# A change to a kernel

A Trainium2 kernel in raw Bass. Each change is traced through the code before it is run; then its result is given, and at the end why.

## The inputs

From the reference program:

~~~python
D_MODEL = 1024
BATCH = 1
SEQ = 1024
DEPTH = 2
DEC_BATCH = 8
DEC_SEQ = 4
PAST_LEN = 256
PAGE_SIZE = 128
N_A_LAYERS = DEPTH // 2
N_B_LAYERS = DEPTH - N_A_LAYERS
SGU_CHUNK = 128
SGU_GROUPS = 8
SGU_GROUP_DIM = D_MODEL // SGU_GROUPS
N_HEADS = 16
HEAD_DIM = D_MODEL // N_HEADS
SB_BLOCK = 128
SB_BIAS_INIT = -8.0
D_FF = ((8 * D_MODEL // 3 + 255) // 256) * 256
NORM_EPS = 1e-6
kernel_name = 'yoco_sgu_stickbreaking_decode_step'
_drawn_inputs = setup_inputs
def setup_inputs(seed: int = 0) -> dict:
    key = jax.random.key(seed)
    ks = jax.random.split(key, 24)
    n_pages = PAST_LEN // PAGE_SIZE
    n_used = DEC_BATCH * n_pages
    n_phys = (n_used * 5) // 4
    def w(k, shape, fan_in):
        return jax.random.normal(k, shape, jnp.float32) * (fan_in ** -0.5)
    def gain(k, shape):
        return 1.0 + 0.02 * jax.random.normal(k, shape, jnp.float32)
    perm = jax.random.permutation(ks[4], n_phys)[:n_used]
    page_table = perm.reshape(DEC_BATCH, n_pages).astype(jnp.int32)
    return {
        'x_prompt': jax.random.normal(ks[0], (BATCH, SEQ, D_MODEL), jnp.float32),
        'x_sample': jax.random.normal(ks[1], (DEC_BATCH, DEC_SEQ, D_MODEL), jnp.float32),
        'cache_k': jax.random.normal(ks[2], (n_phys, PAGE_SIZE, N_HEADS, HEAD_DIM), jnp.float32),
        'cache_v': jax.random.normal(ks[3], (n_phys, PAGE_SIZE, N_HEADS, HEAD_DIM), jnp.float32),
        'page_table': page_table,
        'norm_mix_g': gain(ks[5], (DEPTH, D_MODEL)),
        'a_w_in': w(ks[6], (N_A_LAYERS, D_MODEL, 2 * D_MODEL), D_MODEL),
        'a_v_g': gain(ks[7], (N_A_LAYERS, D_MODEL)),
        'a_ws': w(ks[8], (N_A_LAYERS, SGU_GROUPS, SGU_CHUNK, SGU_CHUNK), SGU_CHUNK),
        'a_bs': 1.0 + 0.02 * jax.random.normal(ks[9], (N_A_LAYERS, SGU_GROUPS, SGU_CHUNK), jnp.float32),
        'a_w_out': w(ks[10], (N_A_LAYERS, D_MODEL, D_MODEL), D_MODEL),
        'kv_norm_g': gain(ks[11], (D_MODEL,)),
        'w_k': w(ks[12], (D_MODEL, D_MODEL), D_MODEL),
        'w_v': w(ks[13], (D_MODEL, D_MODEL), D_MODEL),
        'b_w_q': w(ks[14], (N_B_LAYERS, D_MODEL, D_MODEL), D_MODEL),
        'b_sb_bias': SB_BIAS_INIT + 0.1 * jax.random.normal(ks[21], (N_B_LAYERS, N_HEADS), jnp.float32),
        'b_w_o': w(ks[15], (N_B_LAYERS, D_MODEL, D_MODEL), D_MODEL),
        'norm_ffn_g': gain(ks[16], (DEPTH, D_MODEL)),
        'w_gate': w(ks[17], (DEPTH, D_MODEL, D_FF), D_MODEL),
        'w_up': w(ks[18], (DEPTH, D_MODEL, D_FF), D_MODEL),
        'w_down': w(ks[19], (DEPTH, D_FF, D_MODEL), D_FF),
        'norm_final_g': gain(ks[20], (D_MODEL,)),
    }
def setup_inputs(seed=0):
    import zlib
    import numpy as np
    out = dict(_drawn_inputs(seed))
    spreads = {}
    factors = {'cache_k': 6.479,
     'cache_v': 5.131,
     'a_v_g': 8.328,
     'a_bs': 4.701,
     'kv_norm_g': 7.724,
     'b_w_q': 4.004,
     'b_sb_bias': 8.0,
     'norm_ffn_g': 3.193,
     'norm_final_g': 8.565}
    for name, (base, spread) in spreads.items():
        noise = np.random.default_rng([zlib.crc32(name.encode()), seed]).standard_normal(out[name].shape)
        drawn = base * np.exp(spread * noise) if base else spread * noise
        out[name] = __import__('jax').numpy.asarray(drawn.astype(out[name].dtype))
    for name, factor in factors.items():
        out[name] = (out[name] * factor).astype(out[name].dtype)
    return out
~~~

## The kernel

This version passes the check below. Parts that the changes do not touch are left out, as marked.

~~~python
from contextlib import ExitStack
import concourse.bass as bass
from concourse import mybir
P = 128
F32 = mybir.dt.float32
F32R = mybir.dt.float32r
BF16 = mybir.dt.bfloat16
I32 = mybir.dt.int32
ALU = mybir.AluOpType
ACT = mybir.ActivationFunctionType
D = 1024
KT = D // P
SEQ = 1024
DB, DL = 8, 4
RS = DB * DL
R = SEQ + RS
RT = SEQ // P
NC = 3
CH = R // NC
HEADS, HD = 16, 64
PAIRS = HEADS // 2
DFF = 2816
FT = DFF // P
FG = FT // 2
PAST, PAGE = 256, 128
PAGES = PAST // PAGE
EPS = 1e-6
TB = 512
# ... lines 29 to 37 stand in the diff
T_KQV = T_FFN[0] + 4 * FG + 8 * FG
T_O = T_KQV + 3
T_FFN[1] = T_O + KT
# ... lines 41 to 51 left out
G_MIX0, G_MIX1, G_V, G_KV, G_FFN0, G_FFN1, G_FINAL = range(7)
# ... lines 53 to 56 left out
def freed_by():
    f = {}
    for n in range(KT):
# ... lines 60 to 68 stand in the diff
        for g in range(FG - 1):
            for n in range(4):
                f[q0 + 4 + 6 * g + n] = t0 + 4 + 12 * g + n + 1
            f[q0 + 8 + 6 * g] = f[q0 + 9 + 6 * g] = t0 + 4 + 12 * g + 12
        f[q0 + 6 * FG - 2] = f[q0 + 6 * FG - 1] = t0 + 12 * FG
    return f
FREED = freed_by()
STEPS = [(b, j, max(0, P * j - TB * b)) for b in (1, 0) for j in range((b + 1) * TB // P - 1, -1, -1)]
NS = len(STEPS)
FIRST = [s for s in range(NS) if s == 0 or STEPS[s - 1][0] != STEPS[s][0]]
# ... lines 79 to 94 left out
O_AT = 4
def aux_at(p, item, more=True):
# ... lines 97 to 100 left out
SC = DB * 2 * DL
def lagging(p, c, s, lag):
    if s >= lag:
        return (p, c, s - lag) if s - lag < NS else None
    return (p - 1, 1 - c, s - lag + NS) if not isinstance(p, int) or p > 0 else None
def yoco_step(nc, x_prompt, x_sample, cache_k, cache_v, page_table, norm_mix_g, a_w_in, a_v_g, a_ws, a_bs, a_w_out,
              kv_norm_g, w_k, w_v, b_w_q, b_sb_bias, b_w_o, norm_ffn_g, w_gate, w_up, w_down, norm_final_g,
              y_prompt, y_sample, k_prompt, v_prompt, k_sample, v_sample, sgu_v):
    ds = bass.ds
    n_phys = cache_k.shape[0]
    with ExitStack() as ctx:
        def sb(name, shape, dt=F32, where=ctx):
            return where.enter_context(nc.sbuf_tensor(name, shape, dt))
        def sem(name):
            return ctx.enter_context(nc.semaphore(name))
        with ExitStack() as in_h:
            o_back = sb("o_back", [P, 3, R], where=in_h)
        with ExitStack() as in_h:
            kq = sb("kq", [P, 2, 4, SEQ], F32R, in_h)
            k_s = sb("k_s", [P, 2, RS], where=in_h)
            q_s = sb("q_s", [P, RS], where=in_h)
        K_HI, K_LO, Q_HI, Q_LO = range(4)
        h = sb("h", [P, KT, R])
# ... lines 124 to 129 stand in the diff
        ident_b = sb("ident_b", [P, P], BF16)
        mask_b = sb("mask_b", [P, P], BF16)
        neg_ones = sb("neg_ones", [P, P])
# ... lines 133 to 135 left out
        gains = sb("gains", [P, 7 * KT])
        ones_col = sb("ones_col", [P, KT])
# ... lines 138 to 144 left out
        with ExitStack() as sgu:
# ... lines 146 to 158 left out
            r_v = sb("r_v", [P, R], where=sgu)
        far = ExitStack()
        in_hi = sb("in_hi", [P, KT, R], F32R, far)
        in_lo = sb("in_lo", [P, KT, R], F32R, far)
# ... lines 163 to 168 stand in the diff
            s_sp = s_a = s_fn
            s_bias = sb("s_bias", [1, DB, 2, DL], where=tail)
            s_mask = sb("s_mask", [RS, DB, 2, DL], where=tail)
            page_ids = sb("page_ids", [1, DB * PAGES], I32, tail)
        far.close()
        near.close()
        def ffn_tiles(n, where):
# ... lines 176 to 181 stand in the diff
            sp = sb("sp", [P, 2, 2, TB], where=att)
            sp_part = sb("sp_part", [P, 2, 2, TB], F32R, att)
            a_part = sb("a_part", [P, 2, 2, TB], F32R, att)
            zb = sb("zb", [P, 3, 2, TB], where=att)
# ... lines 186 to 198 left out
        FFN_TILES = (ffn0_tiles, ffn1_tiles)
        with ExitStack() as fin:
            y_t = sb("y_t", [P, KT, R], where=fin)
# ... lines 202 to 207 stand in the diff
        const_in = sem("const_in")
        gain_in = sem("gain_in")
        ws_in_s = sem("ws_in_s")
        x_in_s = [sem(f"x_in_s{i}") for i in range(RT + 1)]
        raw_in = [sem("raw_in0"), sem("raw_in1")]
        pool_const = sem("pool_const")
# ... lines 214 to 219 stand in the diff
        aux_out = sem("aux_out")
        sq_done = sem("sq_done")
        sq_added = sem("sq_added")
# ... lines 223 to 258 left out
        a_done = sem("a_done")
        a_split = sem("a_split")
# ... lines 261 to 266 left out
        chunk_done = sem("chunk_done")
# ... lines 268 to 286 left out
        y_out = sem("y_out")
        def chunks(ap):
# ... lines 289 to 302 stand in the diff
        ys2 = y_sample.rearrange("b l d -> (b l) d")
        sgu2 = sgu_v[0].rearrange("b l d -> (b l) d")
# ... lines 305 to 307 left out
        def _(sync):
            row = 0
            for g in (norm_mix_g, a_v_g, kv_norm_g, norm_ffn_g, norm_final_g):
                src = g.rearrange("l (k p) -> (l k) p", p=P) if len(g.shape) == 2 else g.rearrange("(k p) -> k p", p=P)
                sync.dma_start(gain_rows[row:row + src.shape[0], :], src).then_inc(gain_in, 16)
# ... lines 313 to 319 left out
            def load(q, src, par):
                if not isinstance(q, int) or q >= 2:
                    sync.wait_ge(w_ready, q - 1)
                dst = w_raw[:, par, :]
                if len(src.shape) == 3:
                    dst = dst.rearrange("p (k m) -> p k m", k=KT)
                sync.dma_start(dst, src).then_inc(raw_in[par], 16)
            load(Q_SGU, col_slab(w_in0, KT), 0)
            load(Q_SGU + 1, col_slab(w_in0, KT + 1), 1)
            sync.dma_start(bs_b[:].rearrange("p g t -> p (g t)"),
                           a_bs.rearrange("o g t -> o (g t)").to_broadcast([P, KT * P])).then_inc(const_in, 16)
            sync.dma_start(head_bias[:], b_sb_bias.to_broadcast([P, HEADS])).then_inc(const_in, 16)
# ... lines 332 to 335 left out
            with sync.Fori(1, KT // 2) as i:
                for c in range(2):
                    load(Q_SGU + 2 * i + c, col_slab(w_in0, KT + 2 * i + c), c)
            with sync.Fori(0, KT // 2) as i:
                for c in range(2):
                    load(Q_SGU + KT + 2 * i + c, col_slab(w_in0, 2 * i + c), c)
# ... lines 342 to 367 stand in the diff
            sync.wait_ge(ids_in, 16)
            def load_page(cache, p, n, dst, landed, used=None, value=None):
                page = sync.value_load(page_ids[0:1, n:n + 1], min_val=0, max_val=n_phys - 1)
                if used is not None:
                    sync.wait_ge(used, value)
                sync.dma_start(dst, cache[ds(page, 1), :, ds(p * P, P)].rearrange("o s n -> (o s) n"))\
                    .then_inc(landed, 16)
            def k_pages(p, rnd, turned=None):
                for n in range(PG * rnd, PG * rnd + PG):
                    load_page(ck2, p, n, k_page[:, n % (2 * PG), :], kp_in[rnd % 2],
                              aux_done if n == PG * rnd and turned is not None else None, turned)
            def v_pages(p, used=None):
                for n in range(DB * PAGES):
                    load_page(cv2, p, n, v_page[:, n, :], vp_in, s_pv if n == 0 and used is not None else None, used)
# ... lines 382 to 393 stand in the diff
                    sync.wait_ge(o_out, 2 * p)
# ... lines 395 to 413 stand in the diff
                if n >= 3:
                    sync.wait_ge(in_ready, 32 + n - 2)
                sync.dma_start(o_back[:, n % 3, :], o_dram[n]).then_inc(o_in[n % 3], 16)
            sync.wait_ge(z_done, NS * PAIRS)
            sync.wait_ge(s_scored, 4 * PAIRS)
            sync.wait_ge(in_ready, 32 + PAIRS - 1)
# ... lines 420 to 429 stand in the diff
            sync.wait_ge(y_out, 16 * (RT + 1))
        @block.gpsimd
        def _(pool):
            gp = nc.gpsimd
# ... lines 434 to 439 left out
            gp.memset(ws_s[:], 0.0).then_inc(pool_const, 1)
# ... lines 441 to 451 left out
            gp.tensor_copy(mask_b[:], scratch[:, 0:P]).then_inc(pool_const, 1)
            for n in range(2):
                pool.wait_ge(aux_out, X_LOAD + 2 + n)
                part = ws_t[:, 4 * n:4 * n + 4, :]
                gp.affine_select(out=part, in_=part, pattern=[[0, 4], [1, P]], compare_op=ALU.is_ge, fill=0.0,
                                 base=0, channel_multiplier=-1).then_inc(ws_masked, 1)
            def split(q, step, i, par, gain, scaled, ring=2, used=tile_done):
# ... lines 459 to 465 stand in the diff
                raw = w_raw[:, par, :].rearrange("p (k m) -> p k m", k=KT)
                hi, lo = (x.rearrange("p (k m) -> p k m", k=KT) for x in slot(q))
                if gain is None:
                    one = ones_col[:].unsqueeze(2).to_broadcast([P, KT, P])
                    gp.tensor_tensor(hi, raw, one, ALU.mult).then_inc(w_hi_done, 1)
                else:
                    g8 = gains[:, KT * gain:KT * gain + KT].unsqueeze(2).to_broadcast([P, KT, P])
                    gp.tensor_tensor(hi, raw, g8, ALU.mult).then_inc(w_hi_done, 1)
                    gp.tensor_tensor(raw, raw, g8, ALU.mult).then_inc(w_scaled, 1)
                    pool.wait_ge(w_scaled, scaled)
                pool.wait_ge(w_hi_done, at + 1)
                gp.tensor_tensor(lo, raw, as32(hi), ALU.subtract).then_inc(w_ready, 1)
            scaled = 0
# ... lines 479 to 488 left out
            scaled += 4
            for n in range(2):
                split(Q_WOUT + n, 0, 0, n, None, 0)
# ... lines 492 to 510 stand in the diff
                             fill=MASKED, base=0, channel_multiplier=-1).then_inc(s_mask_done, 1)
# ... lines 512 to 580 stand in the diff
            def bank_free(t):
                if not isinstance(t, int) or t >= 2:
# ... lines 583 to 590 stand in the diff
                        pe.wait_ge(in_ready, first_input + k + 1)
                    ks = slice(k * P, k * P + P)
                    for n, (w, x) in enumerate(((hi, source[0]), (hi, source[1]), (lo, source[0]))):
                        for c in range(NC):
                            last = mm(out[:, c, 0:CH], w[:, ks], x[:, k, c * CH:c * CH + CH],
                                      start=(k == 0 and n == 0), stop=(k == KT - 1 and n == 2))
                last.then_inc(tile_done, 1)
# ... lines 598 to 600 left out
            def row_sums(event):
                pe.wait_ge(sq_added, KT * (event + 1))
# ... lines 603 to 607 left out
            def to_rows(src, x, par):
                for rnd in range(3):
                    aux_free(x + rnd)
                    bank = aux[:, (par + rnd) % 2, :]
                    if rnd < 2:
                        for c in range(4):
                            at = (4 * rnd + c) * P
# ... lines 615 to 627 left out
            for r in range(RT):
                pe.wait_ge(x_in_s[r], 16)
                for n in range(2):
                    x = 3 + 2 * r + n
                    aux_free(x)
                    for c in range(4):
                        at = (4 * n + c) * P
# ... lines 635 to 680 left out
            def projections(t0, q0, first_input, source):
                project(t0, 0, q0, q0, first_input, source)
                project(t0 + 1, 1, q0 + 1, q0 + 1, source=source)
                with pe.Fori(1, KT // 2) as i:
                    for c in range(2):
                        project(t0 + 2 * i + c, c, q0 + 2 * i + c, q0 + c, source=source)
# ... lines 687 to 764 left out
            def values(p, c, s):
                b, j, c0 = STEPS[s]
# ... lines 767 to 769 left out
                first = s in FIRST
# ... lines 771 to 784 left out
            def sample_scores(p, c, rnd):
                pe.wait_ge(aux_out, aux_at(p, ("p", rnd), not isinstance(p, int) or p < PAIRS - 1) + 1)
                for i in range(PG):
                    b, j = divmod(PG * rnd + i, PAGES)
                    at = j * SC + b * 2 * DL
# ... lines 790 to 796 left out
            def x_turn(p, c, item, more):
                order = X_ORDER if more else [x for x in X_ORDER if x[0] == "p"]
                at = order.index(item)
                kind, r = item
                if at == 0:
                    pe.wait_ge(aux_out, X_ATT + NA * p)
                elif order[at - 1][0] == "c":
                    pe.wait_ge(chunk_out, 9 * p + order[at - 1][1] + 1)
                else:
# ... lines 806 to 814 stand in the diff
                        for m, (w, x) in enumerate(((hi, in_hi), (hi, in_lo), (lo, in_hi))):
                            last = mm(xb[:, 0:CW[chunk]], w[:, ks], x[:, k, cols],
                                      start=(k == 0 and m == 0), stop=(k == KT - 1 and m == 2), skip_group_check=True)
                    last.then_inc(chunk_done, 1)
# ... lines 819 to 823 left out
                else:
                    pe.wait_ge(chunk_out, 9 * p + (0 if kind == "k" else 6) + r + 1)
# ... lines 826 to 847 left out
            def sample_values(p, c, half):
# ... lines 849 to 852 left out
                for n in range(half * DB, half * DB + DB):
                    b, j = divmod(n, PAGES)
                    at = b * 2 * DL
# ... lines 856 to 859 left out
            def pair(p, c, more=True):
                for s in range(NS + (0 if more else 2)):
                    if s < NS:
                        scores(p, c, s)
                    if s in X1 and (more or X1[s][0] == "p"):
                        x_turn(p, c, X1[s], more)
                    if s == S_VALUES[1]:
                        sample_values(p, c, 1)
                    at = lagging(p, c, s, 1)
                    if at is not None:
                        take_later(*at)
                    if s in X2 and (more or X2[s][0] == "p"):
                        x_turn(p, c, X2[s], more)
                    sample(p, c, s)
                    if s == S_VALUES[0]:
                        sample_values(p, c, 0)
                    for lag, work in ((2, values), (1, carry)):
                        at = lagging(p, c, s, lag)
                        if at is not None:
                            work(*at)
            def rows_of_first(x, src, ready):
                pe.wait_ge(tile_out, ready)
                for rnd in range(3):
# ... lines 883 to 889 stand in the diff
                    rows_of_first(X_KV, k_first, T_KQV + 1)
            rows_of_first(X_KV + 3, scratch, T_KQV + 3)
            pe.wait_ge(s_mask_done, 3)
            pair(0, 0)
            with pe.Fori(0, (PAIRS - 2) // 2) as i:
                for c in range(2):
# ... lines 896 to 902 stand in the diff
            pe.wait_ge(sq_added, KT * 6)
            aux_free(X_FINAL)
# ... lines 905 to 909 left out
        def _(act):
            fn = nc.scalar.activation
            def squares(k, src, buf, src_sem, value):
                act.wait_ge(src_sem, value)
                if not isinstance(k, int) or k >= 2:
                    act.wait_ge(sq_added, k - 1)
                fn(buf, src, ACT.Square).then_inc(sq_done, 1)
            def rms(event):
                for c in range(NC):
                    x = X_NORM[event] + c
                    act.wait_ge(aux_done, x + 1)
                    fn(scratch[:, c * CH:c * CH + CH], aux[:, x % 2, 0:CH], ACT.Sqrt, bias=eps[:, 0:1],
                       scale=-1.0 / D).then_inc(aux_out, 1)
# ... lines 923 to 1131 left out
            def pair(p, c, more=True):
                act.wait_ge(bias_done, p + 1)
                for s in range(NS + (0 if more else 2)):
                    for lag, work in ((2, weights), (0, biased), (0, exp_part)):
                        at = lagging(p, c, s, lag) if lag or s < NS else None
                        if at is not None:
                            work(*at)
                        if s == V_SPLIT and work == weights:
                            v_high(p)
                    if more and s - 1 in CHUNK_STEP and CHUNK_STEP[s - 1] < 6:
                        k_high(p, c, CHUNK_STEP[s - 1])
                    if not more and s - O_AT in range(PAIRS - 1):
                        n = s - O_AT
                        act.wait_ge(o_in[n % 3], 16 * (n // 3 + 1))
                        act.wait_ge(chunk_done, 9 * (PAIRS - 1))
                        high(o_back[:, n % 3, :], n)
                    if s in X1 and X1[s][0] == "p":
                        turned(p, c, X1[s], more)
                    if s == S_LOG:
                        act.wait_ge(s_m, p + 1)
                        fn(s_fn[:], s_fn[:], ACT.Exp).then_inc(s_e, 1)
                        act.wait_ge(s_e, p + 1)
                        fn(s_fn[:], s_fn[:], ACT.Ln, bias=1.0).then_inc(s_l, 1)
                    if s == S_EXP:
                        act.wait_ge(s_c, p + 1)
                        fn(s_a[:].rearrange("p j n -> p (j n)"), zs, ACT.Exp).then_inc(s_ad, 1)
                    if s == OUT1:
                        crossed(p, 1)
                    if s == OUT0 and (not isinstance(p, int) or p > 0):
                        crossed(p - 1, 0)
                    if s < NS:
                        log_part(p, c, s)
                    if s in X2 and (more or X2[s][0] == "p"):
                        turned(p, c, X2[s], more)
# ... lines 1166 to 1207 left out
        def _(dve):
# ... lines 1209 to 1331 left out
            def capped(p, c, s):
                b, j, c0 = STEPS[s]
                dve.wait_ge(zb_done, NS * p + s + 1)
                if s >= 2 or not isinstance(p, int) or p > 0:
                    dve.wait_ge(sp_split, NS * p + s - 1)
                vec.tensor_scalar(sp[:, s % 2, :, c0:TB], zb[:, s % 3, :, c0:TB], SP_CAP, None, ALU.min)                    .then_inc(m_done, 1)
            def softplus(p, c, s):
                b, j, c0 = STEPS[s]
                z = sp[:, s % 2, :, c0:TB]
                dve.wait_ge(l_done, NS * p + s + 1)
                vec.tensor_tensor(z, zb[:, s % 3, :, c0:TB], z, ALU.max).then_inc(sp_done, 1)
            def softplus_split(p, c, s):
                b, j, c0 = STEPS[s]
                z = sp[:, s % 2, :, c0:TB]
                hi, lo = (sp_part[:, x, :, c0:TB] for x in range(2))
                if s > 0 and s - 1 in CARRY:
                    dve.wait_ge(carry_done, NCARRY * p + CARRY.index(s - 1) + 1)
                elif s > 0 or not isinstance(p, int) or p > 0:
                    dve.wait_ge(c_done, NS * p + s)
                dve.wait_ge(sp_done, NS * p + s + 1)
# ... lines 1352 to 1357 stand in the diff
                dve.wait_ge(c_done, NS * p + s + 1)
                vec.tensor_tensor(z, ps[:, 2:4, c0:TB], z, ALU.add).then_inc(t_done, 1)
            def chunk_evicted(p, c, r):
                n, chunk = divmod(r, NC)
                w = CW[chunk]
                dst = staged[:, chunk].rearrange("p c m -> p (c m)")[:, 0:w]
# ... lines 1364 to 1370 left out
                dve.wait_ge(chunk_done, 9 * p + r + 1)
                vec.tensor_tensor(dst, aux[:, 0, 0:w], r_row[:, CS[chunk]:CS[chunk] + w], ALU.mult).then_inc(chunk_out, 1)
            def k_low(p, c, r):
                n, chunk = divmod(r, NC)
                src = staged[:, chunk].rearrange("p c m -> p (c m)")
                cols = slice(CS[chunk], CS[chunk] + CP[chunk])
                dve.wait_ge(kq_hi, 6 * (p + 1) + r + 1)
                if chunk == 2:
                    if n == 0:
                        vec.tensor_copy(k_s[:, 1 - c, :], src[:, 2 * P:2 * P + RS]).then_inc(k_s_done, 1)
# ... lines 1381 to 1394 left out
            def sample_out(p):
                dve.wait_ge(s_pv, p + 1)
                for e in range(2):
                    rows = slice(HD * e, HD * e + HD)
                    src = aux[rows, 1, 3 * SC:4 * SC].rearrange("p (b c) -> p b c", b=DB)
# ... lines 1400 to 1402 left out
            def pair(p, c, more=True):
                if not isinstance(p, int) or p > 0:
                    dve.wait_ge(s_scored, 4 * p)
                vec.tensor_copy(pair_bias[:, c, :], head_bias[:, ds(2 * p, 2)]).then_inc(bias_done, 1)
                for e in range(2):
                    rows = slice(HD * e, HD * e + HD)
                    vec.tensor_scalar(q_blk[rows, :, DL * e:DL * e + DL],
                                      q_s[rows, :].rearrange("p (b l) -> p b l", b=DB), HD ** -0.5, None, ALU.mult)\
# ... lines 1411 to 1417 stand in the diff
                        softplus_split(*at)
                    if s == V_SPLIT:
# ... lines 1420 to 1425 stand in the diff
                        out(p, 1)
                    if s == S_CAP:
                        dve.wait_ge(s_scored, 4 * p + 4)
                        vec.tensor_scalar(s_fn[:].rearrange("p j n -> p (j n)"), zs, SP_CAP, None, ALU.min)\
                            .then_inc(s_m, 1)
                    if s == S_SOFT:
                        dve.wait_ge(s_l, p + 1)
                        vec.tensor_tensor(s_sp[:].rearrange("p j n -> p (j n)"), zs,
                                          s_fn[:].rearrange("p j n -> p (j n)"), ALU.max).then_inc(s_spd, 1)
                    if more and s - 2 in CHUNK_STEP and CHUNK_STEP[s - 2] < 6:
                        k_low(p, c, CHUNK_STEP[s - 2])
                    if more and s in CHUNK_STEP:
                        chunk_evicted(p, c, CHUNK_STEP[s])
                    if at is not None:
                        logits(*at)
                    if s == S_VALUES[1]:
                        sample_out(p)
                if not more:
                    out(p, 0)
# ... lines 1445 to 1497 left out
~~~

## The check

Each version is built for the chip and then run in the instruction-level simulator with its race detector on. The run must end, and the outputs must be finite and agree with the reference within bounds. A version can fail by a data race, a semaphore race, a deadlock, NaN or inf, wrong values, a read of memory that it has not written, or a refusal by the build. The simulator fills memory that was never written with NaN and refuses most reads of bytes that still belong to an earlier tile.

## Change 1, to the kernel above

~~~diff
--- before.py
+++ after.py
@@ -29,9 +29,18 @@
 SP_CAP = 40.0
 MASKED = -float(2 ** 100)
 Q_SGU, Q_WOUT = 0, 16
-Q_FFN = [24, 24 + 6 * FG + 24 + 8]
-Q_KQV = Q_FFN[0] + 6 * FG
-Q_O = Q_KQV + 3 * PAIRS
+Q_FFN = [24, 24 + 6 * FG]
+Q_END = Q_FFN[1] + 6 * FG
+R_O = 3 * PAIRS
+HALF = D // 2
+JOBS = ([(R_O + n // 2, n % 2) for n in range(12)] + [(n // 2, n % 2) for n in range(2 * R_O)]
+        + [(R_O + n // 2, n % 2) for n in range(12, 2 * KT)])
+NJ = len(JOBS)
+J_KQV = 12
+def kept_at(r):
+    if not isinstance(r, int) or r < R_O:
+        return r + J_KQV // 2
+    return JOBS.index((r, 0)) // 2
 T_SGU = 0
 T_WOUT = T_SGU + 3 * KT
 T_FFN = [T_WOUT + KT, 0]
@@ -60,9 +69,6 @@
         f[Q_SGU + n] = T_SGU + n + 1
         f[Q_SGU + KT + n] = T_SGU + tile_of_gate(n)[0] + 1
         f[Q_WOUT + n] = T_WOUT + n + 1
-        f[Q_O + n] = T_O + n + 1
-    for n in range(3 * PAIRS):
-        f[Q_KQV + n] = T_KQV + n + 1 if n < 3 else NC * (n - 3) + NC
     for q0, t0 in zip(Q_FFN, T_FFN):
         for n in range(4):
             f[q0 + n] = t0 + n + 1
@@ -124,6 +130,9 @@
         r_row = sb("r_row", [P, R])
         scratch = sb("scratch", [P, R])
         w_raw = sb("w_raw", [P, 2, D])
+        with ExitStack() as landed:
+            slab_hi = sb("slab_hi", [P, 2, D], where=landed)
+            slab_lo = sb("slab_lo", [P, 2, D], where=landed)
         w_hi = sb("w_hi", [P, 2, D], F32R)
         w_lo = sb("w_lo", [P, 2, D], F32R)
         ident = sb("ident", [P, P])
@@ -163,6 +172,10 @@
         with ExitStack() as tail:
             mix_sq = sb("mix_sq", [P, R], where=tail)
         with ExitStack() as tail:
+            pre_raw = sb("pre_raw", [P, HALF], where=tail)
+            pre_hi = sb("pre_hi", [P, HALF], F32R, tail)
+            pre_lo = sb("pre_lo", [P, HALF], F32R, tail)
+        with ExitStack() as tail:
             v_row = sb("v_row", [P, RT + 1, P], where=tail)
             q_blk = sb("q_blk", [P, DB, 2 * DL], where=tail)
             s_fn = sb("s_fn", [P, 3, SC], where=tail)
@@ -176,6 +189,9 @@
             return (sb(f"w_hi2_{n}", [P, 2, D], F32R, where), sb(f"w_lo2_{n}", [P, 2, D], F32R, where),
                     sb(f"hid_hi_{n}", [P, 2, 2, R], F32R, where), sb(f"hid_lo_{n}", [P, 2, 2, R], F32R, where),
                     sb(f"gate_{n}", [P, 2, R], where=where), sb(f"up_{n}", [P, 2, R], where=where))
+        with ExitStack() as landed:
+            slab_hi2 = sb("slab_hi2", [P, 2, D], where=landed)
+            slab_lo2 = sb("slab_lo2", [P, 2, D], where=landed)
         with ExitStack() as ffn0:
             ffn0_tiles = ffn_tiles(0, ffn0)
         with ExitStack() as att:
@@ -202,6 +218,8 @@
             y_row = sb("y_row", [P, RT, D], where=fin)
         h_dram = nc.dram_tensor("h_kept", (KT, P, R), F32, kind="Internal").ap()
         o_dram = nc.dram_tensor("o_kept", (PAIRS - 1, P, R), F32, kind="Internal").ap()
+        kept_hi = nc.dram_tensor("kept_hi", (NJ // 2, P, D), F32, kind="Internal").ap()
+        kept_lo = nc.dram_tensor("kept_lo", (NJ // 2, P, D), F32, kind="Internal").ap()
         ys_row = r_row[0:RS, 0:D]
         ps = ctx.enter_context(nc.psum_tensor("ps", [P, 6, TB], F32))
         aux = ctx.enter_context(nc.psum_tensor("aux", [P, 2, TB], F32))
@@ -214,6 +232,12 @@
         w_scaled = sem("w_scaled")
         w_hi_done = sem("w_hi_done")
         w_ready = sem("w_ready")
+        pre_in = sem("pre_in")
+        pre_hi_done = sem("pre_hi_done")
+        pre_scaled = sem("pre_scaled")
+        pre_ready = sem("pre_ready")
+        pre_out = sem("pre_out")
+        slab_in = [sem("slab_in0"), sem("slab_in1")]
         tile_done = sem("tile_done")
         tile_out = sem("tile_out")
         aux_done = sem("aux_done")
@@ -289,14 +313,20 @@
             return ap.rearrange("p (c j) -> p c j", c=NC)
         def slot(q):
             for q0, tiles in zip(Q_FFN, FFN_TILES):
-                if q0 <= q < q0 + 6 * FG and (q - q0) % 4 >= 2 or q == Q_KQV == q0 + 6 * FG:
+                if q0 <= q < q0 + 6 * FG and (q - q0) % 4 >= 2:
                     return tiles[0][:, (q - q0) % 2], tiles[1][:, (q - q0) % 2]
             return w_hi[:, q % 2], w_lo[:, q % 2]
+        def slab_slot(r):
+            if r < 2:
+                return FFN_TILES[0][0][:, r], FFN_TILES[0][1][:, r]
+            return w_hi[:, r % 2], w_lo[:, r % 2]
         def as32(ap):
             return ap.bitcast(F32)
         w_in0, w_out0 = a_w_in[0], a_w_out[0]
         col_slab = lambda w, n: w[:, ds(n * P, P)].rearrange("(k p) m -> p k m", p=P)
         row_slab = lambda w, n: w[ds(n * P, P), :]
+        half_slab = lambda w, n, half: (w[half * HALF:half * HALF + HALF, ds(n * P, P)]
+                                        .rearrange("(k p) m -> p k m", p=P))
         rows_of = lambda ap: ap.rearrange("(c p) m -> p c m", p=P)
         kp2, vp2 = (t[0].rearrange("s h d -> s (h d)") for t in (k_prompt, v_prompt))
         ks2, vs2 = (t.rearrange("b l h d -> (b l) (h d)") for t in (k_sample, v_sample))
@@ -342,26 +372,61 @@
             with sync.Fori(0, KT // 2) as i:
                 for c in range(2):
                     load(Q_WOUT + 2 * i + c, col_slab(w_out0, 2 * i + c), c)
-            def ffn_loads(layer):
-                q0, wg, wu, wd = Q_FFN[layer], w_gate[layer], w_up[layer], w_down[layer]
-                for n in range(4):
-                    load(q0 + n, col_slab(wu if n % 2 else wg, n // 2), n % 2)
-                with sync.Fori(0, FG - 1) as g:
-                    for n in range(4):
-                        load(q0 + 4 + 6 * g + n, col_slab(wu if n % 2 else wg, 2 * g + 2 + n // 2), n % 2)
-                    for n in range(2):
-                        load(q0 + 8 + 6 * g + n, row_slab(wd, 2 * g + n), n)
-                for n in range(2):
-                    load(q0 + 6 * FG - 2 + n, row_slab(wd, FT - 2 + n), n)
-            ffn_loads(0)
+            def ffn_load(layer, n, i=0, par=None):
+                q, wg, wu, wd = Q_FFN[layer] + n + 12 * i, w_gate[layer], w_up[layer], w_down[layer]
+                if n < 4:
+                    load(q, col_slab(wu if n % 2 else wg, n // 2), n % 2)
+                    return
+                g, m = divmod(n - 4, 6)
+                if m < 4 and n < 6 * FG - 2:
+                    load(q, col_slab(wu if m % 2 else wg, 4 * i + 2 * g + 2 + m // 2), n % 2)
+                else:
+                    load(q, row_slab(wd, 4 * i + (2 * g + m - 4 if n < 6 * FG - 2 else n - 6 * FG + FT)), n % 2)
             kqv = (w_k, b_w_q[0], w_v)
-            for n in range(3):
-                load(Q_KQV + n, col_slab(kqv[n], 0), n % 2)
+            def store_part(j, i=0):
+                at, half = j // 2 + 6 * i, j % 2
+                sync.wait_ge(pre_ready, j + 12 * i + 1)
+                for kept, part in ((kept_hi, pre_hi), (kept_lo, pre_lo)):
+                    dst = kept[ds(at, 1)].rearrange("o p d -> (o p) d")
+                    sync.dma_start(dst[:, half * HALF:half * HALF + HALF], as32(part[:])).then_inc(pre_out, 16)
+            def load_part(j, i=0):
+                r, half = JOBS[j]
+                src = half_slab(b_w_o[0], r - R_O, half) if r >= R_O else half_slab(kqv[r % 3], r // 3 + 2 * i, half)
+                sync.dma_start(pre_raw[:].rearrange("p (k m) -> p k m", k=KT // 2), src).then_inc(pre_in, 16)
+            for n in range(16):
+                ffn_load(0, n)
+                if n == 4:
+                    sync.wait_ge(sq_added, 3 * KT)
+                    load_part(0)
+                if n > 4:
+                    store_part(n - 5)
+                    load_part(n - 4)
+            with sync.Fori(0, (FG - 3) // 2) as i:
+                for c in range(12):
+                    ffn_load(0, 16 + c, i)
+                    store_part(J_KQV + c - 1, i)
+                    load_part(J_KQV + c, i)
+            for n in range(2):
+                ffn_load(0, 6 * FG - 2 + n)
+                for m in range(2):
+                    store_part(NJ - 5 + 2 * n + m)
+                    load_part(NJ - 4 + 2 * n + m)
+            store_part(NJ - 1)
+            sync.wait_ge(pre_out, 32 * NJ)
+            def slab(r, slot_r, par, used, value):
+                sync.wait_ge(used, value)
+                for landing, kept in zip((slab_hi2, slab_lo2) if slot_r < 2 else (slab_hi, slab_lo),
+                                         (kept_hi, kept_lo)):
+                    sync.dma_start(landing[:, slot_r % 2], kept[ds(kept_at(r), 1)].rearrange("o p d -> (o p) d"))\
+                        .then_inc(slab_in[par], 16)
+            for r in range(2):
+                slab(r, r, r, tile_done, FREED[Q_FFN[0] + 6 * FG - 4 + r])
             for n in range(KT):
                 sync.wait_ge(tile_out, T_KQV - KT + n + 1)
                 sync.dma_start(h_dram[n], h[:, n, :]).then_inc(h_kept, 16)
-            for n in range(2):
-                load(Q_KQV + 3 + n, col_slab(kqv[n], 1), (3 + n) % 2)
+            for r in (2, 3):
+                sync.wait_ge(slab_in[r % 2], 32)
+                slab(r, r, r % 2, tile_done, T_KQV)
             sync.wait_ge(tile_done, T_KQV)
             sync.wait_ge(sq_added, 4 * KT)
             sync.dma_start(page_ids[:], page_table.rearrange("(o b) n -> o (b n)", o=1)).then_inc(ids_in, 16)
@@ -382,12 +447,9 @@
             for rnd in range(2):
                 k_pages(0, rnd)
             v_pages(0)
-            def pair(p, c, k_slab=True, more=True):
-                q = Q_KQV + 3 * (p + 1)
-                par = (Q_KQV + 3 * (c + 1)) % 2
-                if more:
-                    load(q + 2, col_slab(w_v, p + 1), par)
-                    load(q + 3, col_slab(w_k, p + 2) if k_slab else col_slab(b_w_o[0], 0), 1 - par)
+            slab(4, 4, 0, tile_done, T_KQV + 3)
+            def pair(p, c, more=True):
+                r, r_of = 3 * p + 5, 3 * c + 5
                 for rnd in (2, 3):
                     k_pages(p, rnd, aux_at(p, ("p", rnd - 2), more) + 1)
                 if not isinstance(p, int) or p > 0:
@@ -395,19 +457,18 @@
                     sync.wait_ge(s_out, p)
                     sync.dma_start(o_dram[ds(p - 1, 1)].rearrange("o p r -> (o p) r"), o_t[:]).then_inc(o_kept, 16)
                 if more:
-                    load(q + 4, col_slab(b_w_q[0], p + 2) if k_slab else col_slab(b_w_o[0], 1), par)
+                    slab(r, r_of, r_of % 2, chunk_done, 9 * p + 3)
                     for rnd in (0, 1):
                         k_pages(p + 1, rnd, aux_at(p, ("p", rnd + 2)) + 1)
+                    for n in (1, 2):
+                        slab(r + n, r_of + n, (r_of + n) % 2, chunk_done, 9 * p + 3 + 3 * n)
                     v_pages(p + 1, p + 1)
             pair(0, 0)
             with sync.Fori(0, (PAIRS - 4) // 2) as i:
                 for c in range(2):
                     pair(2 * i + c + 1, 1 - c)
-            pair(PAIRS - 3, (PAIRS - 3) % 2)
-            pair(PAIRS - 2, (PAIRS - 2) % 2, k_slab=False)
-            pair(PAIRS - 1, (PAIRS - 1) % 2, more=False)
-            for n in range(2, 4):
-                load(Q_O + n, col_slab(b_w_o[0], n), n % 2)
+            for p in range(PAIRS - 3, PAIRS):
+                pair(p, p % 2, more=p < PAIRS - 1)
             sync.wait_ge(z_done, NS * (PAIRS - 1))
             for n in range(PAIRS - 1):
                 sync.wait_ge(o_kept, 16 * (n + 1))
@@ -420,10 +481,17 @@
             sync.wait_ge(h_kept, 16 * KT)
             for n in range(KT):
                 sync.dma_start(h[:, n, :], h_dram[n]).then_inc(h_back[n], 16)
-            with sync.Fori(2, KT // 2) as i:
-                for c in range(2):
-                    load(Q_O + 2 * i + c, col_slab(b_w_o[0], 2 * i + c), c)
-            ffn_loads(1)
+            for n in range(2):
+                ffn_load(1, n)
+            for n in range(2, KT):
+                slab(R_O + n, R_O + n, n % 2, tile_done, T_O + n - 1)
+            for n in range(2, 4):
+                ffn_load(1, n)
+            with sync.Fori(0, (FG - 1) // 2) as i:
+                for c in range(12):
+                    ffn_load(1, 4 + c, i)
+            for n in range(2):
+                ffn_load(1, 6 * FG - 2 + n)
             for c in range(Y_DVE):
                 sync.wait_ge(y_dve, c + 1)
                 sync.dma_start(y_prompt[0, c * P:c * P + P, :], y_row[:, c, :]).then_inc(y_out, 16)
@@ -459,7 +527,7 @@
                 at = q + step * i
                 half = at // 2 if isinstance(at, int) else q // 2 + (step // 2) * i
                 pool.wait_ge(raw_in[par], 16 * (half + 1))
-                if q >= 2:
+                if q >= 2 and ring is not None:
                     f = FREED[q - ring]
                     pool.wait_ge(used, f if isinstance(i, int) and i == 0
                                  else f + (FREED[q - ring + step] - f) * i)
@@ -492,19 +560,41 @@
             with pool.Fori(0, 3) as i:
                 for c in range(2):
                     split(Q_WOUT + 2 + c, 2, i, c, None, 0)
-            def ffn_splits(layer):
-                q0 = Q_FFN[layer]
-                for n in range(16):
-                    if n == 2:
-                        pool.wait_ge(tile_done, (T_WOUT, T_O)[layer] + KT)
-                    split(q0 + n, 0, 0, n % 2, None, 0, 2 if n < 2 else 4)
-                with pool.Fori(0, (FG - 3) // 2) as i:
-                    for c in range(12):
-                        split(q0 + 16 + c, 12, i, c % 2, None, 0, 4)
-                for n in range(16 + 6 * (FG - 3), 6 * FG):
-                    split(q0 + n, 0, 0, n % 2, None, 0, 4)
-            ffn_splits(0)
-            pool.wait_ge(sq_added, 3 * KT)
+            def job(j, i=0):
+                r, at = JOBS[j][0], j + 12 * i
+                first = (JOBS[j][1]) * KT // 2
+                pool.wait_ge(pre_in, 16 * (at + 1))
+                if j > 0:
+                    pool.wait_ge(pre_out, 32 * at)
+                raw, hi, lo = (x[:].rearrange("p (k m) -> p k m", k=KT // 2) for x in (pre_raw, pre_hi, pre_lo))
+                if r >= R_O:
+                    one = ones_col[:, 0:KT // 2].unsqueeze(2).to_broadcast([P, KT // 2, P])
+                    gp.tensor_tensor(hi, raw, one, ALU.mult).then_inc(pre_hi_done, 1)
+                    pool.wait_ge(pre_hi_done, at + 1)
+                else:
+                    g = KT * (G_MIX1 if r % 3 == 1 else G_KV) + first
+                    factor = gains[:, g:g + KT // 2].unsqueeze(2).to_broadcast([P, KT // 2, P])
+                    gp.tensor_tensor(hi, raw, factor, ALU.mult).then_inc(pre_hi_done, 1)
+                    gp.tensor_tensor(raw, raw, factor, ALU.mult).then_inc(pre_scaled, 1)
+                    pool.wait_ge(pre_hi_done, at + 1)
+                    pool.wait_ge(pre_scaled, at - J_KQV + 1)
+                gp.tensor_tensor(lo, raw, as32(hi), ALU.subtract).then_inc(pre_ready, 1)
+            q0 = Q_FFN[0]
+            for n in range(16):
+                if n == 2:
+                    pool.wait_ge(tile_done, T_WOUT + KT)
+                split(q0 + n, 0, 0, n % 2, None, 0, 2 if n < 2 else 4)
+                if n >= 4:
+                    job(n - 4)
+            with pool.Fori(0, (FG - 3) // 2) as i:
+                for c in range(12):
+                    split(q0 + 16 + c, 12, i, c % 2, None, 0, 4)
+                    job(J_KQV + c, i)
+            for n in range(2):
+                split(q0 + 6 * FG - 2 + n, 0, 0, n % 2, None, 0, 4)
+                for m in range(2):
+                    job(NJ - 4 + 2 * n + m)
+            pool.wait_ge(pre_out, 32 * NJ)
             gp.memset(s_mask[:], 0.0).then_inc(s_mask_done, 1)
             pool.wait_ge(s_mask_done, 1)
             gp.affine_select(out=s_mask[:], in_=s_mask[:], pattern=[[DL, DB], [0, 2], [1, DL]], compare_op=ALU.is_gt,
@@ -512,69 +602,21 @@
             pool.wait_ge(s_mask_done, 2)
             gp.affine_select(out=s_mask[:], in_=s_mask[:], pattern=[[-DL, DB], [0, 2], [0, DL]], compare_op=ALU.is_ge,
                              fill=MASKED, base=0, channel_multiplier=1).then_inc(s_mask_done, 1)
-            for n in range(2):
-                scaled += 1
-                split(Q_KQV + n, 0, 0, n, (G_KV, G_MIX1)[n], scaled, 4 if n == 0 else 2)
-            for n in range(2, 5):
-                scaled += 1
-                split(Q_KQV + n, 0, 0, n % 2, (G_KV, G_MIX1, G_KV)[n % 3], scaled, 4 if n == 2 else 2)
-            def split_part(part, i, at, gain, n_scaled, used):
-                q, half, par = at + 6 * i, at // 2 + 3 * i, at % 2
-                raw = w_raw[:, par, :].rearrange("p (k m) -> p k m", k=KT)
-                hi, lo = (x[:, par, :].rearrange("p (k m) -> p k m", k=KT) for x in (w_hi, w_lo))
-                if gain is None:
-                    factor = ones_col[:].unsqueeze(2).to_broadcast([P, KT, P])
-                else:
-                    factor = gains[:, KT * gain:KT * gain + KT].unsqueeze(2).to_broadcast([P, KT, P])
-                if part == 0:
-                    pool.wait_ge(raw_in[par], 16 * (half + 1))
-                    pool.wait_ge(chunk_done, used)
-                    gp.tensor_tensor(hi, raw, factor, ALU.mult).then_inc(w_hi_done, 1)
-                elif part == 1 and gain is not None:
-                    gp.tensor_tensor(raw, raw, factor, ALU.mult).then_inc(w_scaled, 1)
-                elif part == 2:
-                    if gain is not None:
-                        pool.wait_ge(w_scaled, n_scaled)
-                    pool.wait_ge(w_hi_done, q + 1)
-                    gp.tensor_tensor(lo, raw, as32(hi), ALU.subtract).then_inc(w_ready, 1)
-            def a_low(p, c, s):
-                b, j, c0 = STEPS[s]
-                pool.wait_ge(a_done, NS * p + s + 1)
-                gp.tensor_tensor(a_part[:, 1, :, c0:TB], zb[:, s % 3, :, c0:TB], as32(a_part[:, 0, :, c0:TB]),
-                                 ALU.subtract).then_inc(a_split, 1)
             def o_low(n):
                 pool.wait_ge(hi_done, 32 + n + 1)
                 gp.tensor_tensor(in_lo[:, n, :], o_back[:, n % 3, :], as32(in_hi[:, n, :]), ALU.subtract)\
                     .then_inc(in_ready, 1)
-            def pair(i, at, last_slabs=False, more=True):
-                p, c = 2 * i + at, at % 2
-                q = Q_KQV + 3 * (at + 1)
-                for s in range(NS + (0 if more else 2)):
-                    lag = lagging(p, c, s, 2)
-                    if lag is not None:
-                        a_low(*lag)
-                    if s in (0, 1) and at > 0:
-                        split_part(s + 1, i, q + 1, G_MIX1 if more else None, scaled + 3 * p, 9 * p)
-                    if more and s in (4, 5, 6):
-                        split_part(s - 4, i, q + 2, G_KV, scaled + 3 * p + 1, 9 * p + 3)
-                    if more and s in (7, 8, 9):
-                        split_part(s - 7, i, q + 3, None if last_slabs else G_KV, scaled + 3 * p + 2, 9 * p + 6)
-                    if more and s == 11:
-                        split_part(0, i, q + 4, None if last_slabs else G_MIX1, scaled + 3 * p + 3, 9 * p + 9)
-                    if not more and s - O_AT in range(PAIRS - 1):
-                        o_low(s - O_AT)
-            pair(0, 0)
-            with pool.Fori(0, (PAIRS - 4) // 2) as i:
-                for c in range(2):
-                    pair(i, 1 + c)
-            pair(0, PAIRS - 3)
-            pair(0, PAIRS - 2, last_slabs=True)
-            pair(0, PAIRS - 1, more=False)
-            scaled += 3 * (PAIRS - 2) + 1
-            with pool.Fori(0, 3) as i:
-                for c in range(2):
-                    split(Q_O + 2 + c, 2, i, c, None, 0)
-            ffn_splits(1)
+            for n in range(PAIRS - 1):
+                o_low(n)
+            q0 = Q_FFN[1]
+            for n in range(4):
+                pool.wait_ge(tile_done, T_O + KT - 1 + min(n, 1))
+                split(q0 + n, 0, 0, n % 2, None, 0, None)
+            for n in range(4, 6):
+                split(q0 + n, 0, 0, n % 2, None, 0, 4)
+            with pool.Fori(0, (FG - 1) // 2) as i:
+                for c in range(12):
+                    split(q0 + 6 + c, 12, i, c % 2, None, 0, 4)
         @block.tensor
         def _(pe):
             mm = nc.tensor.matmul
@@ -583,8 +625,10 @@
                     pe.wait_ge(tile_out, t - 1)
             def project(t, par, q, slab, first_input=None, source=(in_hi, in_lo)):
                 pe.wait_ge(w_ready, q + 1)
+                project_from(slot(slab), t, par, first_input, source)
+            def project_from(parts, t, par, first_input=None, source=(in_hi, in_lo)):
                 bank_free(t)
-                hi, lo = slot(slab)
+                hi, lo = parts
                 out = ps[:, 3 * par:3 * par + 3, :]
                 for k in range(KT):
                     if first_input is not None:
@@ -806,9 +850,10 @@
                     pe.wait_ge(aux_out, aux_at(p, order[at - 1], more) + 1)
                 if kind == "c":
                     n, chunk = divmod(r, NC)
+                    r_of = 3 * (c + 1) + n
                     if chunk == 0:
-                        pe.wait_ge(w_ready, Q_KQV + 3 * (p + 1) + n + 1)
-                    hi, lo = slot(Q_KQV + 3 * (c + 3) + n)
+                        pe.wait_ge(slab_in[r_of % 2], 32 * (r_of // 2 + 1) + 48 * (p - c))
+                    hi, lo = slab_slot(r_of)
                     cols = slice(CS[chunk], CS[chunk] + CW[chunk])
                     for k in range(KT):
                         ks = slice(k * P, k * P + P)
@@ -883,7 +928,8 @@
                     aux_free(x + rnd)
                     turn_rows(aux[:, (x + rnd) % 2, :], src[:, CS[rnd]:CS[rnd] + CW[rnd]], rnd)
             for n in range(3):
-                project(T_KQV + n, (T_KQV + n) % 2, Q_KQV + n, Q_KQV + n, 24 if n == 0 else None)
+                pe.wait_ge(slab_in[n % 2], 32 * (n // 2 + 1))
+                project_from(slab_slot(n), T_KQV + n, (T_KQV + n) % 2, 24 if n == 0 else None)
                 if n == 0:
                     row_sums(3)
                 if n == 1:
@@ -896,7 +942,9 @@
                     pair(2 * i + c + 1, 1 - c)
             pair(PAIRS - 1, 1, more=False)
             pe.wait_ge(aux_out, X_NORM[4])
-            projections(T_O, Q_O, 32, far_in)
+            for n in range(KT):
+                pe.wait_ge(slab_in[n % 2], 32 * ((R_O + n) // 2 + 1))
+                project_from(slab_slot(R_O + n), T_O + n, n % 2, 32 if n == 0 else None)
             ffn(1, 40, 4, near_in)
             for n in range(KT - 2, KT):
                 result_to_rows(n)
@@ -1352,6 +1400,11 @@
                 vec.tensor_copy(hi, z).then_inc(sp_hi_done, 1)
                 dve.wait_ge(sp_hi_done, NS * p + s + 1)
                 vec.tensor_tensor(lo, z, as32(hi), ALU.subtract).then_inc(sp_split, 1)
+            def a_low(p, c, s):
+                b, j, c0 = STEPS[s]
+                dve.wait_ge(a_done, NS * p + s + 1)
+                vec.tensor_tensor(a_part[:, 1, :, c0:TB], zb[:, s % 3, :, c0:TB], as32(a_part[:, 0, :, c0:TB]),
+                                  ALU.subtract).then_inc(a_split, 1)
             def logits(p, c, s):
                 b, j, c0 = STEPS[s]
                 z = zb[:, s % 3, :, c0:TB]
@@ -1411,7 +1464,7 @@
                         .then_inc(q_blk_done, 1)
                 vec.tensor_scalar(s_bias[:], head_bias[0:1, ds(2 * p, 2)].unsqueeze(1).unsqueeze(3)
                                   .to_broadcast([1, DB, 2, DL]), -1.0, None, ALU.mult).then_inc(q_blk_done, 1)
-                for s in range(NS + (0 if more else 1)):
+                for s in range(NS + (0 if more else 2)):
                     at = lagging(p, c, s, 1)
                     if at is not None:
                         softplus(*at)
@@ -1420,6 +1473,9 @@
                         v_low(p)
                     if s < NS:
                         capped(p, c, s)
+                    before = lagging(p, c, s, 2)
+                    if before is not None:
+                        a_low(*before)
                     if s == OUT0 and (not isinstance(p, int) or p > 0):
                         out(p - 1, 0)
                     if s == OUT1:
~~~

### Trace

Step 1. The diff in order.
- Constants: Q_FFN becomes [24, 90], the KQV and O slabs leave the q numbering, JOBS has 64 entries, `kept_at` is added.
- `freed_by`: the Q_KQV and Q_O entries go.
- SBUF: slab_hi/slab_lo are placed before w_hi/w_lo, pre_raw/pre_hi/pre_lo go in a tail stack, slab_hi2/slab_lo2 before the FFN 0 tiles.
- DRAM: kept_hi and kept_lo, 32 rows each. Semaphores: pre_* and slab_in[2].
- Sync: `ffn_load`, `store_part`, `load_part`, `slab`, new order in pairs and in the tail.
- Pool: `job` interleaved with the FFN 0 splits. `split_part` and `a_low` leave Pool, `ring=None` is added, the FFN 1 splits use a new loop base.
- PE: `project_from`, slab_in waits in x_turn, KQV and O.
- DVE: `a_low` at lag 2, and NS + 2 steps in the last pair.

Step 2. Are the kept rows right? Jobs 0..11 are O slabs 24..29 (rows 0..5), jobs 12..59 are r = 0..23 (rows 6..29), jobs 60..63 are r = 30, 31 (rows 30, 31). `kept_at(30)` = 60//2 = 30, and `kept_at(r)` = r + 6 for KQV. `store_part(11 + c, i)` at i=1, c=0 stores job 23 in row 11, half 1, which is r = 5. The half slab has four k tiles and lands in columns half*512, matching [p, (k m)]. In the loop r%3 is unchanged by 6i and r//3 gains 2i. Rows agree.

Step 3. Is the single set of pre buffers ordered? `load_part(j+1)` follows `sync.wait_ge(pre_ready, j + 12 * i + 1)`. Both DMAs of job at-1 precede the overwrite by `pool.wait_ge(pre_out, 32 * at)`, and no later store can have been issued by then, so the value cannot be met by other increments. Sync trips: n=15 stores 10 and loads 11. The loop ends with store 58 and load 59. The tail stores 59..63. Counts close at pre_out = 2048.
pre_raw overlaps mix_sq. The wait is `sync.wait_ge(sq_added, 3 * KT)`. Which events use mix_sq is in left-out lines, so that stays open.

Step 4. Do the slab counts hold? slab_in[0] gets r = 0, 2, 4, ...; each slab adds 32. x_turn at p=0, n=0: r_of 3, wait 64 (r1, r3). At p=2, c=0: 64 + 96 = 160, and r = 9 needs 5*32 = 160. At p=3, c=1: 128 + 96 = 224 = 7*32. Slot reuse: r=5 replaces r=3 after chunk_done 3, r=6 replaces r=4 after 6, r=7 replaces r=5 after 9. The Trainium skill warns in its DMA page that two DMAs sharing one semaphore can fill a partial count; here the next slab of a parity is issued only after the earlier one has been consumed or waited for, and PE waits for all 32. This closes.

Step 5. First slabs: r=0, 1 land in the bytes of w_hi2_0/w_lo2_0, after FREED[24+62] = FREED[24+63] = t0 + 124, the last use of that slot. r=2, 3 wait for tile_done T_KQV, after slabs 64 and 65 in w_hi. The r=1 slab is read by tile T_KQV+1 while tile T_KQV is evicted. Where k_first lies is not printed, so an overlap there cannot be settled.

Step 6. `a_low` on DVE: step s waits for a_done of s-2, which Activation produces in its step s from logits that DVE issued in step s-1. No circle. The last pair has steps NS and NS+1, so s-2 reaches NS-1. All inputs are in SBUF, legal for Vector.

Step 7. O phase. r=24, 25 come in pair 6 (r = 23, 24, 25). PE waits 32*13 = 416 for r=24. Slab n=2 waits for tile_done T_O+1, when slot 0 is free. FFN 1 loads q=90, 91 wait w_ready 89 and 90, both reached at the end of FFN 0. Pool split 90 waits T_O+7 (r=30 consumed), split 91 waits T_O+8. These close.

Step 8. FFN 1 splits. After n = 0..5 comes `with pool.Fori(0, (FG - 1) // 2)`, five trips, with `split(q0 + 6 + c, 12, i, c % 2, None, 0, 4)`. The wait is `f + (FREED[q - ring + step] - f) * i`, a straight line through two FREED entries. Is FREED linear from q0+2 on?
- c=0: FREED[q0+2] = t0+3, from `f[q0 + n] = t0 + n + 1`. FREED[q0+14] is the 8+6g form with g=1: t0+4+12+12 = t0+28. Difference 25.
- c=1: FREED[q0+3] = t0+4, FREED[q0+15] = t0+28, difference 24.
- c=2: t0+5 and t0+29, difference 24.
Only c=0 is off: q0+2 is a gate slab of the prologue, while q0+14 is a down slab. The FFN 0 loop starts at q0+16, so its base q0+12 is already in the steady part.

Step 9. The waits for c=0 by trip are t0+3, t0+28, t0+53, t0+78, t0+103. True release of q0+26 is t0+52, of q0+38 t0+76, of q0+50 t0+100. Too late is not at once fatal, so the consumer must be compared.
- i=2 splits q0+30 = 4+6*4+2, consumed by tile t0+4+48+2 = t0+54. Waiting for 53 completed tiles is satisfiable.
- i=3 splits q0+42 (g=6, n=2), consumed by tile t0+78. Waiting for count t0+78 means tiles through t0+77 done. The last of those uses q0+41, already split. Satisfiable.
- i=4 splits q0+54 = 4+6*8+2, and FREED[q0+54] = t0+4+96+3 = t0+103. Its own tile is t0+102, and the count t0+103 is reached only when that tile is done.

Step 10. The circle: Pool waits tile_done >= t0+103 before it writes q0+54 and raises w_ready. PE must run tile t0+102 to reach that count, and `pe.wait_ge(w_ready, q + 1)` in `project` needs that slab split. The body of `ffn` is left out, but FREED gives one tile per gate/up slab in this order, and each `project` raises tile_done once. No other engine raises tile_done in the printed lines. Sync then stops as well on w_ready in `load`.

Step 11. Weighing: the stop in FFN 1 on the last trip is certain on every schedule. The open places (mix_sq use, k_first placement) are only possible and would show earlier as a race. The forecast is a hang: Pool waits for a tile that needs the slab Pool has not split.

Verdict before the run: it deadlocks (chance of passing: 3 in 100).

### Result

The version read memory that it had not written, or went out of bounds.

~~~text
RuntimeError: Attempt to read data for sbuf tensor w_hi2_0 (id: 60) accessed memory that's potentially conflicting with
  - slab_hi2 (line 119, 
~~~

## Trying a fix

The message refuses a read of `w_hi2_0` (id: 60) on bytes that conflict with `slab_hi2`, allocated at line 119; the rest is cut. Change 1 puts `slab_hi2` and `slab_lo2` under the FFN 0 tiles. Its `slab` lands r = 0 and 1 through those names, while `slab_slot` gives PE `w_hi2_0` and `w_lo2_0`. `slab_hi` under `w_hi` repeats the slip. A repair must write through the names PE reads. The Trainium skill's DMA page says that a float32r destination casts and that only GpSimd casts, so Pool must issue these loads. Whether the build takes an F32 view written from Sync for the float32r operands is open, likely why the aliases existed. The FFN 1 line of steps 8 to 10 is mended too.

~~~diff
--- before.py
+++ after.py
@@ -131,7 +131,4 @@
         scratch = sb("scratch", [P, R])
         w_raw = sb("w_raw", [P, 2, D])
-        with ExitStack() as landed:
-            slab_hi = sb("slab_hi", [P, 2, D], where=landed)
-            slab_lo = sb("slab_lo", [P, 2, D], where=landed)
         w_hi = sb("w_hi", [P, 2, D], F32R)
         w_lo = sb("w_lo", [P, 2, D], F32R)
@@ -190,7 +187,4 @@
                     sb(f"hid_hi_{n}", [P, 2, 2, R], F32R, where), sb(f"hid_lo_{n}", [P, 2, 2, R], F32R, where),
                     sb(f"gate_{n}", [P, 2, R], where=where), sb(f"up_{n}", [P, 2, R], where=where))
-        with ExitStack() as landed:
-            slab_hi2 = sb("slab_hi2", [P, 2, D], where=landed)
-            slab_lo2 = sb("slab_lo2", [P, 2, D], where=landed)
         with ExitStack() as ffn0:
             ffn0_tiles = ffn_tiles(0, ffn0)
@@ -414,18 +408,7 @@
             store_part(NJ - 1)
             sync.wait_ge(pre_out, 32 * NJ)
-            def slab(r, slot_r, par, used, value):
-                sync.wait_ge(used, value)
-                for landing, kept in zip((slab_hi2, slab_lo2) if slot_r < 2 else (slab_hi, slab_lo),
-                                         (kept_hi, kept_lo)):
-                    sync.dma_start(landing[:, slot_r % 2], kept[ds(kept_at(r), 1)].rearrange("o p d -> (o p) d"))\
-                        .then_inc(slab_in[par], 16)
-            for r in range(2):
-                slab(r, r, r, tile_done, FREED[Q_FFN[0] + 6 * FG - 4 + r])
             for n in range(KT):
                 sync.wait_ge(tile_out, T_KQV - KT + n + 1)
                 sync.dma_start(h_dram[n], h[:, n, :]).then_inc(h_kept, 16)
-            for r in (2, 3):
-                sync.wait_ge(slab_in[r % 2], 32)
-                slab(r, r, r % 2, tile_done, T_KQV)
             sync.wait_ge(tile_done, T_KQV)
             sync.wait_ge(sq_added, 4 * KT)
@@ -448,7 +431,5 @@
                 k_pages(0, rnd)
             v_pages(0)
-            slab(4, 4, 0, tile_done, T_KQV + 3)
             def pair(p, c, more=True):
-                r, r_of = 3 * p + 5, 3 * c + 5
                 for rnd in (2, 3):
                     k_pages(p, rnd, aux_at(p, ("p", rnd - 2), more) + 1)
@@ -458,9 +439,6 @@
                     sync.dma_start(o_dram[ds(p - 1, 1)].rearrange("o p r -> (o p) r"), o_t[:]).then_inc(o_kept, 16)
                 if more:
-                    slab(r, r_of, r_of % 2, chunk_done, 9 * p + 3)
                     for rnd in (0, 1):
                         k_pages(p + 1, rnd, aux_at(p, ("p", rnd + 2)) + 1)
-                    for n in (1, 2):
-                        slab(r + n, r_of + n, (r_of + n) % 2, chunk_done, 9 * p + 3 + 3 * n)
                     v_pages(p + 1, p + 1)
             pair(0, 0)
@@ -484,6 +462,4 @@
             for n in range(2):
                 ffn_load(1, n)
-            for n in range(2, KT):
-                slab(R_O + n, R_O + n, n % 2, tile_done, T_O + n - 1)
             for n in range(2, 4):
                 ffn_load(1, n)
@@ -603,4 +579,25 @@
             gp.affine_select(out=s_mask[:], in_=s_mask[:], pattern=[[-DL, DB], [0, 2], [0, DL]], compare_op=ALU.is_ge,
                              fill=MASKED, base=0, channel_multiplier=1).then_inc(s_mask_done, 1)
+            def slab(r, slot_r, par, used, value):
+                pool.wait_ge(used, value)
+                for dst, kept in zip(slab_slot(slot_r), (kept_hi, kept_lo)):
+                    gp.dma_start(dst, kept[ds(kept_at(r), 1)].rearrange("o p d -> (o p) d"))\
+                        .then_inc(slab_in[par], 16)
+            for r in range(2):
+                slab(r, r, r, tile_done, FREED[Q_FFN[0] + 6 * FG - 4 + r])
+            for r in (2, 3):
+                pool.wait_ge(slab_in[r % 2], 32)
+                slab(r, r, r % 2, tile_done, T_KQV)
+            slab(4, 4, 0, tile_done, T_KQV + 3)
+            def pair_slabs(p, c):
+                r, r_of = 3 * p + 5, 3 * c + 5
+                for n in range(3):
+                    slab(r + n, r_of + n, (r_of + n) % 2, chunk_done, 9 * p + 3 + 3 * n)
+            pair_slabs(0, 0)
+            with pool.Fori(0, (PAIRS - 4) // 2) as i:
+                for c in range(2):
+                    pair_slabs(2 * i + c + 1, 1 - c)
+            for p in range(PAIRS - 3, PAIRS - 1):
+                pair_slabs(p, p % 2)
             def o_low(n):
                 pool.wait_ge(hi_done, 32 + n + 1)
@@ -609,13 +606,17 @@
             for n in range(PAIRS - 1):
                 o_low(n)
+            for n in range(2, KT):
+                slab(R_O + n, R_O + n, n % 2, tile_done, T_O + n - 1)
             q0 = Q_FFN[1]
             for n in range(4):
                 pool.wait_ge(tile_done, T_O + KT - 1 + min(n, 1))
                 split(q0 + n, 0, 0, n % 2, None, 0, None)
-            for n in range(4, 6):
+            for n in range(4, 16):
                 split(q0 + n, 0, 0, n % 2, None, 0, 4)
-            with pool.Fori(0, (FG - 1) // 2) as i:
+            with pool.Fori(0, (FG - 3) // 2) as i:
                 for c in range(12):
-                    split(q0 + 6 + c, 12, i, c % 2, None, 0, 4)
+                    split(q0 + 16 + c, 12, i, c % 2, None, 0, 4)
+            for n in range(6 * FG - 2, 6 * FG):
+                split(q0 + n, 0, 0, n % 2, None, 0, 4)
         @block.tensor
         def _(pe):
~~~

Every slab now lands under the name that PE reads, behind the same waits, and no landing alias is left. Pool already waits for `pre_out`, and its order of slabs, `o_low`, O slabs and FFN 1 splits makes no circle. The split count is 16 + 48 + 2 = 66, with the loop on a straight part of FREED. Acceptance of Pool's float32r DMA and the open places of steps 3 and 5 remain risks, so the odds are about even. Chance of passing: 54 in 100.

The patched version passed the check.

The pass confirms the naming cause; the patched version was not run on a chip. The FFN 1 hunk removes a hang that follows from the printed counts; the body of `ffn` is left out, and no run tested the hunk alone. The slab hunks bring the same words to the same bytes. "Pool must issue these loads" is too strong, and the reason given for the aliases was a guess. Sync's queue for these loads is given up, so they now stand in Pool's order.

## Why change 1 failed

The rule comes from the check text: the simulator refuses most reads of bytes that still belong to an earlier tile. Here the bytes were last written as `slab_hi2` and then read as `w_hi2_0`. Before the change Pool wrote the slabs through `slot` or straight into `w_hi` and `w_lo`, the names that PE reads. By the code, a chip would find the intended words even in the failing version, since PE waits for `slab_in`; only the checker objects to this read (not run on a chip).

The second fault, which no run reached, has its own rule: a wait written as a straight line in `i` matches the release on every trip only where FREED is linear. A value above the release may still be met, as on the third and fourth trips here, but it may never ask for a tile that needs the slab being split or a later one. The patched loop takes its waits from `FREED[q0+12]` = t0+19 and `FREED[q0+24]` = t0+43, both in the steady part and 24 apart.

The trace in hindsight. Step 5 missed the fault. It wrote that r=0, 1 "land in the bytes of w_hi2_0/w_lo2_0" and then tested only the timing. It never asked under which name PE reads, although `slab` and `slab_slot` are both printed. Step 4 likewise counted `slab_in` and slots but not names.

Steps 8 to 10 recount correctly, so the hang is a second fault on the printed lines. It sits in FFN 1, after the KQV projections, and the failing run never got there. Step 11 therefore ranked a later fault first, and the verdict named the wrong way to fail. The patched version mends both places.

To carry over. When a change fills a buffer through an aliasing tensor, compare the tensor name of the write with that of the read, because this simulator refuses most such reads even where address, data and waits agree. Then rank any hang found by where it falls in program order.
